# A change to a kernel

A Trainium2 kernel in Tile. Each change is traced through the code before it is run; then its result is given, and at the end why.

## The inputs

From the reference program:

~~~python
D_MODEL = 2048
BATCH = 1
SEQ = 512
DEPTH = 2
HEAD_DIM = 64
MIX_WIDTH = D_MODEL // 4
BRANCH_W = MIX_WIDTH // 2
N_HEADS = BRANCH_W // HEAD_DIM
N_IN_PARTS = 8
ROPE_THETA = 10000.0
DIL_PAIRS = ((128, 1), (512, 4), (2048, 16))
DIL_STEPS = 128
MOBA_BLOCK = 256
MOBA_TOPK = 3
DIFF_HEAD_DIM = HEAD_DIM // 2
Q_BLOCK = 128
RMS_EPS = 1e-6
N_ODD = DEPTH // 2
kernel_name = "hybrid_dilated_moba_diff_stickbreak"
_drawn_inputs = setup_inputs
def setup_inputs(seed: int = 0) -> dict:
    key = jax.random.key(seed)
    ks = jax.random.split(key, 8)
    x = jax.random.normal(ks[0], (BATCH, SEQ, D_MODEL), jnp.float32)
    norm_g = 1.0 + 0.02 * jax.random.normal(ks[1], (DEPTH, D_MODEL), jnp.float32)
    w_in = jax.random.normal(ks[2], (DEPTH, D_MODEL, N_IN_PARTS * BRANCH_W), jnp.float32) * D_MODEL ** -0.5
    w_out = jax.random.normal(ks[3], (DEPTH, MIX_WIDTH, D_MODEL), jnp.float32) * MIX_WIDTH ** -0.5
    diff_lam = 0.1 * jax.random.normal(ks[4], (N_ODD, 4, DIFF_HEAD_DIM), jnp.float32)
    diff_subln_g = 1.0 + 0.02 * jax.random.normal(ks[5], (N_ODD, HEAD_DIM), jnp.float32)
    final_norm_g = 1.0 + 0.02 * jax.random.normal(ks[6], (D_MODEL,), jnp.float32)
    return {"x": x, "norm_g": norm_g, "w_in": w_in, "w_out": w_out,
            "diff_lam": diff_lam, "diff_subln_g": diff_subln_g,
            "final_norm_g": final_norm_g}
def setup_inputs(seed=0):
    import zlib
    import numpy as np
    out = dict(_drawn_inputs(seed))
    spreads = {}
    factors = {'norm_g': 3.974, 'diff_lam': 5.062, 'diff_subln_g': 89.246, 'final_norm_g': 21.604}
    for name, (base, spread) in spreads.items():
        noise = np.random.default_rng([zlib.crc32(name.encode()), seed]).standard_normal(out[name].shape)
        drawn = base * np.exp(spread * noise) if base else spread * noise
        out[name] = __import__('jax').numpy.asarray(drawn.astype(out[name].dtype))
    for name, factor in factors.items():
        out[name] = (out[name] * factor).astype(out[name].dtype)
    return out
~~~

## The kernel

This version passes the check below.

~~~python
import math
from contextlib import ExitStack
import numpy as np
import ml_dtypes
import concourse.bass as bass
import concourse.tile as tile
import concourse.bacc as bacc
from concourse import mybir
from concourse.bass_utils import run_bass_kernel_spmd
F32 = mybir.dt.float32
F32R = mybir.dt.float32r
BF = mybir.dt.bfloat16
I32 = mybir.dt.int32
AF = mybir.ActivationFunctionType
OP = mybir.AluOpType
S = 512
D = 2048
KT = D // 128
NT = S // 128
HD = 64
EPS = 1e-6
NEG = -1e30
LAMBDA_INIT = 0.8 - 0.6 * math.exp(-0.3)
SWAP16 = [(i + 16) % 32 for i in range(32)]
OFF = [0, 512, 896, 1152]
WID = [512, 384, 256, 128]
QOFF = [0, 128, 384, 768]
UNITS = 40
class Body:
    def __init__(self, ctx, tc, a):
        self.tc = tc
        self.nc = tc.nc
        self.a = a
        pool = lambda n, b, **k: ctx.enter_context(tc.tile_pool(name=n, bufs=b, **k))
        self.cp = pool("consts", 1)
        self.hp = pool("h", 1)
        self.wp = pool("w", 3)
        self.ap = pool("attn", 1)
        self.sp = pool("small", 4)
        self.ps = pool("ps", 1, space=bass.MemoryType.PSUM)
        self.dp = pool("spill", 1, space=bass.MemoryType.DRAM)
        self.raw = {}
        self.whi = {}
        self.wlo = {}
        self.nload = 0
        self.nsplit = 0
        self.gh = 0
    def bank(self, tag, name):
        n = {"acc": 2, "s": 3, "t": 2, "o": 1}[tag]
        return self.ps.tile([128, 512], F32, tag=tag, bufs=n, name=name)
    def consts(self):
        nc, a, cp = self.nc, self.a, self.cp
        def load(n, dt=F32, eng=None):
            t = cp.tile(list(a[n].shape), dt, name=n)
            (eng or nc.scalar).dma_start(t, a[n])
            return t
        self.g = load("gcols")
        self.ident = load("ident")
        self.mask_a = load("mask_a", BF)
        self.cnt_a = load("cnt_a", BF)
        self.mask_c = load("mask_c", BF)
        self.keep_d = load("keep_d", BF)
        self.negd = load("negd", BF)
        self.identb = load("identb", BF)
        tri = self.tmp("trif")[:, :256]
        nc.scalar.dma_start(tri, a["tri"])
        self.tri = cp.tile([128, 256], F32R, name="tri_r")
        nc.vector.tensor_copy(self.tri, tri)
        self.blk = load("blk")
        self.ones = cp.tile([128, 1], F32, name="ones")
        nc.vector.memset(self.ones, 1.0)
        self.sg = load("sg")
        dl = load("dlam")
        pr = cp.tile([128, 2, 32], F32, name="lam_pr")
        sm = cp.tile([128, 2], F32, name="lam_sm")
        for i in range(2):
            nc.vector.scalar_tensor_tensor(pr[:, i], dl[:, 2 * i], 1.0, dl[:, 2 * i + 1],
                                           op0=OP.mult, op1=OP.mult, accum_out=sm[:, i:i + 1])
        ex = cp.tile([128, 2], F32, name="lam_ex")
        nc.scalar.activation(ex, sm, AF.Exp)
        self.neglam = cp.tile([128, 1], F32, name="neglam")
        nc.vector.tensor_tensor(self.neglam, ex[:, 1:2], ex[:, 0:1], op=OP.subtract)
        nc.vector.tensor_scalar(self.neglam, self.neglam, -LAMBDA_INIT, None, op0=OP.add)
        self.sgc = cp.tile([128, 1], F32, name="sgc")
        nc.vector.tensor_scalar(self.sgc, self.sg, 1.0 - LAMBDA_INIT, None, op0=OP.mult)
    def load_unit(self):
        u = self.nload
        if u >= 2 * UNITS:
            return
        self.nload += 1
        t = self.wp.tile([128, 1024], F32, tag="raw", bufs=3, name="raw")
        self.nc.sync.dma_start(t, self.a["w"][u])
        self.raw[u] = t
    def split_half(self):
        u, half = divmod(self.nsplit, 2)
        if u >= 2 * UNITS:
            return
        self.nsplit += 1
        if half == 0:
            self.whi[u] = self.wp.tile([128, 1024], F32R, tag="whi", bufs=2, name="whi")
            self.wlo[u] = self.wp.tile([128, 1024], F32R, tag="wlo", bufs=2, name="wlo")
        w = slice(512 * half, 512 * half + 512)
        t, h, l = self.raw[u][:, w], self.whi[u][:, w], self.wlo[u][:, w]
        self.nc.scalar.activation(h, t, AF.Copy)
        self.nc.vector.tensor_tensor(l, t, h.bitcast(F32), op=OP.subtract)
    def tick(self, lead=2):
        while self.nload < min(self.gh // 2 + 4, 2 * UNITS):
            self.load_unit()
        while self.nsplit < min(self.gh + 1 + lead, 4 * UNITS):
            self.split_half()
        self.gh += 1
    def mm3(self, out, lh, ll, rh, rl, first, last):
        mm = self.nc.tensor.matmul
        mm(out, lhsT=lh, rhs=rh, start=first, stop=False)
        mm(out, lhsT=lh, rhs=rl, start=False, stop=False)
        mm(out, lhsT=ll, rhs=rh, start=False, stop=last)
    def rstd(self, ss, n, mul, add=None):
        nc = self.nc
        t = lambda nm, dt=F32: self.sp.tile([128, n], dt, name=nm, tag=f"{nm}{n}", bufs=2)
        v, b, y, nv, q = t("rs_v"), t("rs_b", I32), t("rs_y", I32), t("rs_n"), t("rs_q")
        if add is None:
            nc.vector.tensor_scalar(v, ss, mul, EPS, op0=OP.mult, op1=OP.add)
        else:
            nc.vector.scalar_tensor_tensor(v, ss, mul, add, op0=OP.mult, op1=OP.add)
        nc.vector.tensor_scalar(b, v.bitcast(I32), 1, None, op0=OP.logical_shift_right)
        nc.vector.tensor_scalar(y, b, -1.0, float(0x5F3759DF), op0=OP.mult, op1=OP.add)
        nc.vector.tensor_scalar(nv, v, -0.5, None, op0=OP.mult)
        yf = y.bitcast(F32)
        r = self.sp.tile([128, n], F32, name="rs_r", tag=f"rs_r{n}", bufs=2)
        for i in range(3):
            nc.vector.tensor_tensor(q, yf, yf, op=OP.mult)
            nc.vector.tensor_tensor(q, q, nv, op=OP.mult)
            nc.vector.scalar_tensor_tensor(r, q, 1.5, yf, op0=OP.add, op1=OP.mult)
            yf = r
        return r
    def new_h(self, l):
        self.HH = self.hp.tile([128, KT, S], F32R, tag="HH", name=f"hh{l}")
        self.HL = self.hp.tile([128, KT, S], F32R, tag="HL", name=f"hl{l}")
        self.ss = self.ap.tile([128, S], F32, tag="ss", name=f"ss{l}")
    def make_h(self, x, l, kt):
        nc = self.nc
        g = self.g[:, l, kt:kt + 1]
        nc.scalar.activation(self.HH[:, kt], x, AF.Copy, scale=g)
        nc.vector.scalar_tensor_tensor(self.HL[:, kt], x, g, self.HH[:, kt].bitcast(F32),
                                       op0=OP.mult, op1=OP.subtract)
        self.square(x, kt)
    def square(self, x, kt):
        nc = self.nc
        sq = self.tmp("sq")
        nc.scalar.activation(sq, x, AF.Square)
        if kt == 0:
            nc.gpsimd.tensor_copy(self.ss, sq)
        else:
            nc.gpsimd.tensor_tensor(self.ss, self.ss, sq, op=OP.add)
    def load_x(self, src, kt):
        x = self.tmp("xr")
        self.nc.sync.dma_start(x, src[kt])
        return x
    def stats(self):
        p = self.bank("o", "ssp")
        for t in range(NT):
            self.nc.tensor.matmul(p[:, t:t + 1], lhsT=self.ss[:, 128 * t:128 * t + 128], rhs=self.ones,
                                  start=True, stop=True)
        self.rcol = self.rstd(p[:, :NT], NT, 1.0 / D)
    def replicate(self):
        p = self.bank("t", "rep")
        for t in range(NT):
            self.nc.tensor.transpose(p[:, 128 * t:128 * t + 128],
                                     self.rcol[:, t:t + 1].to_broadcast([128, 128]), self.ident)
        self.R = self.ap.tile([128, S], F32, tag="R", bufs=1, name="R")
        self.nc.scalar.activation(self.R, p, AF.Copy)
    def tables(self, l):
        nc = self.nc
        t = self.ap.tile([128, 2, S], F32, tag="rope", name="rope")
        nc.sync.dma_start(t, self.a["rope"][l])
        self.cosr, self.sinr = t[:, 0], t[:, 1]
        nc.vector.tensor_tensor(self.cosr, self.cosr, self.R, op=OP.mult)
        nc.vector.tensor_tensor(self.sinr, self.sinr, self.R, op=OP.mult)
    def v_unit_half(self, u, half, kt):
        h, l = self.whi[u], self.wlo[u]
        w = slice(512 * half, 512 * half + 512)
        for t in range(NT):
            ts = slice(128 * t, 128 * t + 128)
            self.mm3(self.vps[t], self.HH[:, kt, ts], self.HL[:, kt, ts], h[:, w], l[:, w],
                     kt == 0, kt == KT - 1)
    def v_evac(self):
        nc = self.nc
        self.V = self.ap.tile([128, NT, 8, 2, HD], F32R, tag="V", name="V")
        for t in range(NT):
            src = self.vps[t].rearrange("p (h d) -> p h d", d=HD)
            r = self.rcol[:, t:t + 1]
            nc.scalar.activation(self.V[:, t, :, 0], src, AF.Copy, scale=r)
            nc.vector.scalar_tensor_tensor(self.V[:, t, :, 1], src, r, self.V[:, t, :, 0].bitcast(F32),
                                           op0=OP.mult, op1=OP.subtract)
    def chunk_half(self, u, half):
        h, l = self.whi[u], self.wlo[u]
        second = u % 2
        if not second and half == 0:
            self.acc = self.bank("acc", "acc")
        for j in range(4 * half, 4 * half + 4):
            kt = 8 * second + j
            w = slice(128 * j, 128 * j + 128)
            self.mm3(self.acc, h[:, w], l[:, w], self.HH[:, kt], self.HL[:, kt], kt == 0, kt == KT - 1)
    def tmp(self, name):
        return self.ap.tile([128, S], F32, tag="tmp", bufs=7, name=name)
    def rope(self, acc):
        nc = self.nc
        c, s, h = self.tmp("rc"), self.tmp("rs"), self.tmp("rh")
        nc.vector.tensor_tensor(s, acc, self.sinr, op=OP.mult)
        nc.vector.tensor_tensor(c, acc, self.cosr, op=OP.mult)
        nc.vector.stream_shuffle(h, s, SWAP16)
        nc.gpsimd.tensor_tensor(c, c, h, op=OP.add)
        return c
    def stack2(self, st, src, two):
        nc = self.nc
        for i in range(2):
            p = slice(64 * i, 64 * i + 64)
            o = slice(64 - 64 * i, 128 - 64 * i)
            if two:
                a, b = 2 * i, 2 * i + 1
                nc.scalar.activation(st[p, a], src[p], AF.Copy)
                nc.vector.tensor_tensor(st[p, b], src[p], st[p, a].bitcast(F32), op=OP.subtract)
                nc.gpsimd.dma_start(st[o, a], st[p, b])
                nc.gpsimd.dma_start(st[o, b], st[p, a])
            else:
                a = 4 + i
                nc.scalar.activation(st[p, a], src[p], AF.Copy)
                nc.vector.tensor_tensor(st[o, a], src[p], st[p, a].bitcast(F32), op=OP.subtract)
    def stack4(self, st, src, key):
        nc = self.nc
        z = 4 * key
        hi, lo = self.tmp("hi"), self.tmp("lo")
        sf = st.bitcast(F32)
        nc.scalar.activation(hi.bitcast(F32R), src, AF.Copy)
        nc.vector.tensor_tensor(lo.bitcast(F32R), src, hi, op=OP.subtract)
        for i in range(4):
            p = slice(32 * i, 32 * i + 32)
            nc.sync.dma_start(sf[0:32, z + i], hi[p])
            nc.sync.dma_start(sf[32:64, z + i], lo[p])
        if key:
            nc.gpsimd.dma_start(sf[64:96, z:z + 4], sf[32:64, z:z + 4])
            nc.gpsimd.dma_start(sf[96:128, z:z + 4], sf[0:32, z:z + 4])
        else:
            nc.gpsimd.dma_start(sf[64:128, z:z + 4], sf[0:64, z:z + 4])
    def softmax(self, prob, m, den, sm, qk, mask, scale, counts):
        nc = self.nc
        b01, b2, b3 = (self.bank("s", f"s{i}") for i in range(3))
        place = {0: b01[:, 0:128], 1: b01[:, 128:384], 2: b2[:, :384], 3: b3}
        for t in (3, 2, 0, 1):
            qk(place[t], t)
        for t in (3, 2, 0, 1):
            n = 128 * (t + 1)
            p = prob[:, QOFF[t]:QOFF[t] + n]
            nc.vector.tensor_tensor_reduce(p, place[t], mask[:, 512 - n:], -scale, 3e38,
                                           OP.add, OP.min, m[:, t:t + 1])
            kw = {} if counts else dict(accum_out=den[:, t:t + 1])
            nc.scalar.activation(p, p, AF.Exp, bias=m[:, t:t + 1], scale=-1.0, **kw)
        if counts:
            for t in (3, 2, 0, 1):
                n = 128 * (t + 1)
                p = prob[:, QOFF[t]:QOFF[t] + n]
                nc.vector.scalar_tensor_tensor(p, p, 1.0, self.cnt_a[:, 512 - n:], op0=OP.mult, op1=OP.mult,
                                               accum_out=den[:, t:t + 1])
    def cols(self, name):
        t = self.sp.tile([128, 4], F32, name=name, tag=name)
        return t
    def ab_head(self, br, h, Q, mask, counts):
        nc = self.nc
        st = {}
        i = h % 2
        def qk(out, t):
            n = 128 * (t + 1)
            for arr in range(2):
                nc.tensor.matmul(out, lhsT=Q[:, 2 * i + arr, 128 * t:128 * t + 128], rhs=Q[:, 4 + i, :n],
                                 start=arr == 0, stop=arr == 1)
        def s1():
            prob = st["p"] = self.ap.tile([128, 1280], F32, tag="prob", bufs=2, name="prob")
            m, den = self.cols("m"), self.cols("den")
            self.softmax(prob, m, den, None, qk, mask, 0.125, counts)
            nc.vector.reciprocal(den, den)
            for t in (3, 2, 1, 0):
                p = prob[:, QOFF[t]:QOFF[t] + 128 * (t + 1)]
                nc.vector.tensor_scalar(p, p, den[:, t:t + 1], None, op0=OP.mult)
        steps = [s1] + self.tail_steps(st, 4 * br + h)
        return steps
    def c_head(self, h, Q):
        nc = self.nc
        st = {}
        def sub(j):
            i = (2 * h + j) % 4
            def qk(out, t):
                n = 128 * (t + 1)
                nc.tensor.matmul(out, lhsT=Q[:, i, 128 * t:128 * t + 128], rhs=Q[:, 4 + i, :n],
                                 start=True, stop=True)
            prob = st["p" if j == 0 else "p1"] = self.ap.tile(
                [128, 1280], F32, tag="prob", bufs=2, name="prob")
            if j == 0:
                if h % 2 == 0:
                    self.den[h // 2] = self.sp.tile([128, 4, 2], F32, name="den2", tag="den2")
                st["d0"] = den = self.den[h // 2][:, :, h % 2]
            else:
                st["d1"] = den = self.cols("den")
            self.softmax(prob, self.cols("m"), den, None, qk, self.mask_c, 1.0 / math.sqrt(32.0), False)
        def comb():
            p0, p1, d0, d1 = st["p"], st["p1"], st["d0"], st["d1"]
            nc.vector.reciprocal(d1, d1)
            nc.vector.scalar_tensor_tensor(d1, d1, self.neglam[:, 0:1], d0, op0=OP.mult, op1=OP.mult)
            for t in (3, 2, 1, 0):
                s = slice(QOFF[t], QOFF[t] + 128 * (t + 1))
                nc.vector.scalar_tensor_tensor(p0[:, s], p1[:, s], d1[:, t:t + 1], p0[:, s],
                                               op0=OP.mult, op1=OP.add)
        return [lambda: sub(0), lambda: sub(1), comb] + self.tail_steps(st, h)
    def new_pt(self, st):
        t = self.ap.tile([128, 2, 1280], F32R, tag="pt", bufs=2, name="pt")
        st["h"], st["l"] = t[:, 0], t[:, 1]
    def tail_steps(self, st, vh):
        nc = self.nc
        def tr(c, bank, col):
            for t in range(c, NT):
                nc.tensor.transpose(bank[:, col + 128 * (t - c):col + 128 * (t - c) + 128],
                                    st["p"][:, QOFF[t] + 128 * c:QOFF[t] + 128 * c + 128], self.ident)
        def evac(src, o, w):
            h, l = st["h"][:, o:o + w], st["l"][:, o:o + w]
            nc.scalar.activation(h, src, AF.Copy)
            nc.vector.tensor_tensor(l, src, h.bitcast(F32), op=OP.subtract)
        def t1():
            self.new_pt(st)
            for c in range(2):
                b = self.bank("t", "pt")
                tr(c, b, 0)
                evac(b[:, :WID[c]], OFF[c], WID[c])
        def t2():
            b = self.bank("t", "pt")
            tr(2, b, 0)
            tr(3, b, 256)
            evac(b[:, :384], OFF[2], 384)
        return [t1, t2, lambda: self.pv(st, vh)]
    def pv(self, st, vh):
        nc = self.nc
        b = self.bank("o", "ops")
        for c in range(NT):
            for k in "hl":
                nc.tensor.matmul(b[:, 128 * c:], lhsT=self.V[:, c, vh], rhs=st[k][:, OFF[c]:OFF[c] + WID[c]],
                                 start=c == 0 and k == "h", stop=c == NT - 1 and k == "l")
        i = vh % 2
        if i == 0:
            self.O[vh // 2] = self.ap.tile([128, S], F32, tag="opair", bufs=4, name="opair")
        o = self.O[vh // 2]
        p = slice(64 * i, 64 * i + 64)
        q = slice(64 - 64 * i, 128 - 64 * i)
        t = self.tmp("ot")
        nc.scalar.activation(t[p], b[q], AF.Copy)
        nc.vector.tensor_tensor(o[p], b[p], t[p], op=OP.add)
    def d_head(self, h, Q):
        nc = self.nc
        st = {}
        i = h % 2
        def d1():
            nc.scalar.preload_act_table_set("natural_log_exp_and_others")
            st["z"] = [self.bank("s", "z") for _ in range(3)] + [self.bank("t", "z")]
            spt = self.ap.tile([128, 2, 1280], F32R, tag="pt", bufs=2, name="spt")
            st["sh"], st["sl"] = spt[:, 0], spt[:, 1]
            sp = e = self.ap.tile([128, 1280], F32, tag="prob", bufs=2, name="spe")
            for c in (3, 2, 1, 0):
                z = st["z"][c]
                for arr in range(2):
                    nc.tensor.matmul(z[:, :WID[c]], lhsT=Q[:, 2 * i + arr, 128 * c:128 * c + 128],
                                     rhs=Q[:, 4 + i, 128 * c:], start=arr == 0, stop=arr == 1)
            for cs in ((3, 2, 1), (0,)):
                full = slice(OFF[cs[-1]], OFF[cs[0]] + WID[cs[0]])
                sl = {c: slice(OFF[c], OFF[c] + WID[c]) for c in cs}
                for c in cs:
                    nc.scalar.activation(e[:, sl[c]], st["z"][c][:, :WID[c]], AF.Abs)
                nc.scalar.activation(e[:, full], e[:, full], AF.Exp, scale=-1.0)
                nc.scalar.activation(e[:, full], e[:, full], AF.Ln, bias=1.0)
                for c in cs:
                    nc.vector.scalar_tensor_tensor(sp[:, sl[c]], st["z"][c][:, :WID[c]], 0.0, e[:, sl[c]],
                                                   op0=OP.max, op1=OP.add)
                    dg = slice(OFF[c], OFF[c] + 128)
                    nc.vector.tensor_tensor(sp[:, dg], sp[:, dg], self.keep_d, op=OP.mult)
            for full in (slice(512, 1280), slice(0, 512)):
                nc.scalar.activation(st["sh"][:, full], sp[:, full], AF.Copy)
                nc.vector.tensor_tensor(st["sl"][:, full], sp[:, full], st["sh"][:, full].bitcast(F32),
                                        op=OP.subtract)
        def d2():
            self.new_pt(st)
            at = self.ap.tile([128, 1280], F32, tag="prob", bufs=2, name="at")
            mm = nc.tensor.matmul
            for c in (3, 2, 1, 0):
                z = st["z"][c]
                mm(z[:, :128], lhsT=self.identb, rhs=self.negd, start=False, stop=False, skip_group_check=True)
                for e in range(c, NT):
                    w = self.tri[:, 0:128] if e == c else self.tri[:, 128:256]
                    for k in ("sh", "sl"):
                        mm(z[:, 128 * (e - c):WID[c]], lhsT=w, rhs=st[k][:, OFF[e]:OFF[e] + WID[e]],
                           start=False, stop=e == NT - 1 and k == "sl", skip_group_check=True)
                s = slice(OFF[c], OFF[c] + WID[c])
                nc.scalar.activation(at[:, s], z[:, :WID[c]], AF.Exp)
                nc.scalar.activation(st["h"][:, s], at[:, s], AF.Copy)
                nc.vector.tensor_tensor(st["l"][:, s], at[:, s], st["h"][:, s].bitcast(F32), op=OP.subtract)
        return [d1, d2, lambda: self.pv(st, 4 + h)]
    def gate(self, acc, pr):
        nc = self.nc
        g, t = self.tmp("gr"), self.tmp("gt")
        nc.vector.scalar_tensor_tensor(g, acc, 0.5, self.R, op0=OP.mult, op1=OP.mult)
        nc.scalar.activation(t, g, AF.Tanh)
        G = self.tmp("G")
        nc.vector.scalar_tensor_tensor(G, t, 1.0, g, op0=OP.add, op1=OP.mult)
        self.G[pr] = G
    def y_pair(self, pr):
        nc = self.nc
        y = self.tmp("y")
        nc.vector.tensor_tensor(y, self.O[pr], self.G[pr], op=OP.mult)
        nc.scalar.activation(self.YH[:, pr], y, AF.Copy)
        nc.vector.tensor_tensor(self.YL[:, pr], y, self.YH[:, pr].bitcast(F32), op=OP.subtract)
    def subln(self, pr):
        nc = self.nc
        st = {}
        def a():
            sq = self.tmp("osq")
            nc.scalar.activation(sq, self.O[pr], AF.Square)
            p = self.bank("t", "msp")
            for t in range(NT):
                nc.tensor.matmul(p[:, 2 * t:2 * t + 2], lhsT=sq[:, 128 * t:128 * t + 128], rhs=self.blk,
                                 start=True, stop=True)
            den = self.den[pr].rearrange("p a b -> p (a b)")
            d2 = self.sp.tile([128, 8], F32, name="d2", tag="d2")
            nc.vector.scalar_tensor_tensor(d2, den, EPS, den, op0=OP.mult, op1=OP.mult)
            st["r"] = self.rstd(p[:, :2 * NT], 2 * NT, 1.0 / HD, d2)
        def b():
            p = self.bank("t", "msr")
            rb = self.tmp("rb").rearrange("p (a b) -> p a b", b=HD)
            nc.vector.tensor_copy(rb, st["r"].unsqueeze(2).to_broadcast([128, 8, HD]))
            for t in range(NT):
                nc.tensor.transpose(p[:, 128 * t:128 * t + 128],
                                    rb[:, 2 * t:2 * t + 2].rearrange("p a b -> p (a b)"), self.ident)
            o = self.O[pr]
            nc.vector.scalar_tensor_tensor(o, p, self.sgc[:, 0:1], o, op0=OP.mult, op1=OP.mult)
        return [a, b]
    def outproj(self, l, xsrc, evac):
        nc = self.nc
        u0 = l * UNITS + 32
        xs = {}
        for dc in range(16):
            if dc == 0:
                for k in range(3):
                    xs[k] = self.load_x(xsrc, k)
            u, half = u0 + dc // 2, dc % 2
            self.tick()
            if dc + 3 < 16:
                xs[dc + 3] = self.load_x(xsrc, dc + 3)
            acc = self.bank("acc", "oacc")
            h = self.whi[u].rearrange("p (e d) -> p e d", e=4)
            lo = self.wlo[u].rearrange("p (e d) -> p e d", e=4)
            for e in range(4):
                w = slice(128 * half, 128 * half + 128)
                self.mm3(acc, h[:, e, w], lo[:, e, w], self.YH[:, e], self.YL[:, e], e == 0, e == 3)
            evac(dc, acc, xs.pop(dc))
    def layer(self, l):
        u0 = l * UNITS
        self.vps = [self.bank("s", "v") for _ in range(3)] + [self.bank("t", "v")]
        for kt in range(KT):
            self.tick()
            if l == 0 and kt + 2 < KT:
                self.make_h(self.x0.pop(kt + 2), 0, kt + 2)
                if kt + 5 < KT:
                    self.x0[kt + 5] = self.load_x(self.a["xt"], kt + 5)
            self.v_unit_half(u0 + kt // 2, kt % 2, kt)
        self.O, self.G, self.den = {}, {}, {}
        todo = {}
        at = lambda hu, f, prio=0: todo.setdefault(hu, []).append((prio, f))
        at(1, self.stats)
        at(1, self.v_evac)
        at(2, self.replicate)
        at(2, lambda: self.tables(l))
        st = {}
        def done_chunk(ci, hu, acc):
            if ci < 8:
                br, pr, isk = ci // 4, (ci // 2) % 2, ci % 2
                if not isk:
                    st[br, pr] = self.ap.tile([128, 8, S], F32R, tag="st", bufs=2, name="st")
                if l == 1 and br == 1:
                    t = self.tmp("dq")
                    self.nc.vector.scalar_tensor_tensor(t, acc, 1.0 if isk else 0.125, self.R,
                                                        op0=OP.mult, op1=OP.mult)
                    two = isk
                else:
                    t = self.rope(acc)
                    two = not isk
                if l == 1 and br == 0:
                    at(hu + 1, lambda: self.stack4(st[br, pr], t, isk), 2)
                else:
                    at(hu + 1, lambda: self.stack2(st[br, pr], t, two), 2)
            else:
                self.gate(acc, ci - 8)
        def start_head(b, br, h):
            def run():
                Q = st[br, h // 2]
                if l == 0:
                    steps = self.ab_head(br, h, Q, self.mask_c if br else self.mask_a, br == 0)
                    pos = [0, 3, 4, 5]
                elif br == 0:
                    steps = self.c_head(h, Q)
                    pos = [0, 2, 3, 5, 6, 7]
                else:
                    steps = self.d_head(h, Q)
                    pos = [0, 3, 5]
                at(b, steps[0], 1)
                for p, s in zip(pos[1:], steps[1:]):
                    at(b + p, s)
            return run
        for hh in range(8):
            b = 12 + 4 * hh
            at(b - 1, start_head(b, hh // 4, hh % 4))
        if l == 1:
            for pr in range(2):
                s = self.subln(pr)
                at(25 + 8 * pr, s[0])
                at(27 + 8 * pr, s[1])
        def ynew():
            y = self.ap.tile([128, 8, S], F32R, tag="st", bufs=2, name="y")
            self.YH, self.YL = y[:, 0:4], y[:, 4:8]
        at(36, ynew)
        for pr in range(4):
            at(37 + 4 * pr if pr < 3 else 48, lambda pr=pr: self.y_pair(pr))
        for hu in range(49):
            if hu < 48:
                self.tick()
            if hu % 4 == 0 and hu > 0:
                at(hu, lambda acc=self.acc: done_chunk(hu // 4 - 1, hu, acc), 2 if hu < 48 else -1)
            for _, f in sorted(todo.pop(hu, []), key=lambda e: e[0]):
                f()
            if hu < 48:
                u = u0 + 8 + hu // 2
                self.chunk_half(u, hu % 2)
    def run(self):
        nc = self.nc
        self.x0 = {}
        for kt in range(2):
            self.x0[kt] = self.load_x(self.a["xt"], kt)
            self.load_unit()
        for kt in range(2, 5):
            self.x0[kt] = self.load_x(self.a["xt"], kt)
        self.consts()
        self.new_h(0)
        for kt in range(2):
            self.make_h(self.x0.pop(kt), 0, kt)
        self.layer(0)
        x1d = self.dp.tile([KT, 128, S], F32, name="x1d")
        self.new_h(1)
        def evac0(dc, acc, xr):
            x1 = self.tmp("x1")
            nc.vector.tensor_tensor(x1, acc, xr, op=OP.add)
            nc.sync.dma_start(x1d[dc], x1)
            self.make_h(x1, 1, dc)
        self.outproj(0, self.a["xt"], evac0)
        self.layer(1)
        X2 = self.hp.tile([128, KT, S], F32, tag="HH", name="x2")
        self.ss = self.ap.tile([128, S], F32, tag="ss", name="ssf")
        def evac1(dc, acc, xr):
            nc.vector.tensor_tensor(X2[:, dc], acc, xr, op=OP.add)
            self.square(X2[:, dc], dc)
        self.outproj(1, x1d, evac1)
        self.stats()
        self.replicate()
        for dc in range(KT):
            eng = nc.vector
            eng.scalar_tensor_tensor(X2[:, dc], X2[:, dc], self.g[:, 2, dc:dc + 1], self.R,
                                     op0=OP.mult, op1=OP.mult)
            (nc.sync if dc % 2 else nc.scalar).dma_start(self.a["out"][dc], X2[:, dc])
def _tables(half, rep):
    inv = (np.float32(10000.0) ** (-np.arange(half, dtype=np.float32) / np.float32(half))).astype(np.float32)
    ang = (np.arange(S, dtype=np.float32)[:, None] * inv[None, :]).astype(np.float32)
    cos, sin = np.cos(ang).astype(np.float32), np.sin(ang).astype(np.float32)
    c, s = [], []
    for p in range(128):
        q = (p // 32) % (half // 16)
        f = 16 * q + p % 16
        c.append(cos[:, f])
        s.append(sin[:, f] if p % 32 < 16 else -sin[:, f])
    return np.ascontiguousarray(np.stack(c)), np.ascontiguousarray(np.stack(s))
def _consts():
    cosab, sinab = _tables(32, 0)
    cosc, sinc = _tables(16, 0)
    q = np.arange(128)[:, None]
    j = np.arange(512)[None, :] - 384
    dist = q - j
    cnt = ((dist <= 128).astype(np.float32) + (dist % 4 == 0) + (dist % 16 == 0)) * (dist >= 0)
    mask_a = np.where(cnt > 0, 0.0, NEG).astype(ml_dtypes.bfloat16)
    mask_c = np.where(dist >= 0, 0.0, NEG).astype(ml_dtypes.bfloat16)
    s = np.arange(128)[:, None]
    t = np.arange(128)[None, :]
    keep = (t > s).astype(ml_dtypes.bfloat16)
    negd = np.where(t > s, 0.0, NEG).astype(ml_dtypes.bfloat16)
    tri = np.concatenate([-(s >= t).astype(np.float32), -np.ones((128, 128), np.float32)], axis=1)
    blk = np.zeros((128, 2), np.float32)
    blk[:64, 0] = 1
    blk[64:, 1] = 1
    return dict(ident=np.eye(128, dtype=np.float32), identb=np.eye(128).astype(ml_dtypes.bfloat16),
                rope=np.stack([np.stack([cosab, sinab], 1), np.stack([cosc, sinc], 1)]),
                cnt_a=cnt.astype(ml_dtypes.bfloat16),
                mask_a=mask_a, mask_c=mask_c, keep_d=keep, negd=negd, tri=tri, blk=blk)
def _weights(w_in, w_out):
    perm = np.concatenate([np.arange(0, 16), np.arange(32, 48), np.arange(16, 32), np.arange(48, 64)])
    pairs = [np.concatenate([64 * h + perm for h in (2 * p, 2 * p + 1)]) for p in range(2)]
    plain = [np.arange(128 * p, 128 * p + 128) for p in range(2)]
    out = np.empty((2, UNITS, 128, 1024), w_in.dtype)
    for l in range(2):
        w = w_in[l]
        v = np.concatenate([w[:, 512:768], w[:, 1536:1792]], axis=1)
        out[l, 0:8] = v.reshape(8, 2, 128, 512).transpose(0, 2, 1, 3).reshape(8, 128, 1024)
        cols = []
        for br in range(2):
            for p in range(2):
                sel = pairs[p] if l == 0 else plain[p]
                cols += [1024 * br + sel, 1024 * br + 256 + sel]
        for br in range(2):
            for p in range(2):
                cols.append(1024 * br + 768 + plain[p])
        for i, c in enumerate(cols):
            out[l, 8 + 2 * i:10 + 2 * i] = w[:, c].reshape(2, 8, 128, 128).transpose(0, 2, 1, 3).reshape(2, 128, 1024)
        out[l, 32:40] = w_out[l].reshape(4, 128, 8, 256).transpose(2, 1, 0, 3).reshape(8, 128, 1024)
    return out.reshape(2 * UNITS, 128, 1024)
_PROG = {}
def _build(ins):
    nc = bacc.Bacc("TRN2", target_bir_lowering=False, num_devices=1)
    a = {n: nc.dram_tensor(n, v.shape, mybir.dt.from_np(v.dtype), kind="ExternalInput").ap()
         for n, v in ins.items()}
    a["out"] = nc.dram_tensor("out_0_dram", (KT, 128, S), F32, kind="ExternalOutput").ap()
    with tile.TileContext(nc) as tc, ExitStack() as ctx:
        body = Body(ctx, tc, a)
        ctx.enter_context(tc.manual_schedule())
        body.run()
    return nc
def kernel(x, norm_g, w_in, w_out, diff_lam, diff_subln_g, final_norm_g):
    x, norm_g, w_in, w_out = (np.asarray(v) for v in (x, norm_g, w_in, w_out))
    diff_lam, diff_subln_g, final_norm_g = (np.asarray(v) for v in (diff_lam, diff_subln_g, final_norm_g))
    ins = _consts()
    ins["xt"] = np.ascontiguousarray(x[0].T).reshape(KT, 128, S)
    ins["w"] = _weights(w_in, w_out)
    g = np.stack([norm_g[0], norm_g[1], final_norm_g])
    ins["gcols"] = np.ascontiguousarray(g.reshape(3, KT, 128).transpose(2, 0, 1))
    ins["dlam"] = np.ascontiguousarray(np.broadcast_to(diff_lam[0][None], (128, 4, 32)))
    ins["sg"] = np.concatenate([diff_subln_g[0], diff_subln_g[0]]).reshape(128, 1)
    nc = _build(ins)
    r = run_bass_kernel_spmd(nc, [ins], core_ids=[0])
    out = r.results[0]["out_0_dram"]
    return np.ascontiguousarray(out.reshape(D, S).T).reshape(1, S, D)
~~~

## The check

Each version is built for the chip and then run in the instruction-level simulator with its race detector on. The run must end, and the outputs must be finite and agree with the reference within bounds. A version can fail by a data race, a semaphore race, a deadlock, NaN or inf, wrong values, a read of memory that it has not written, or a refusal by the build. The simulator fills memory that was never written with NaN and refuses most reads of bytes that still belong to an earlier tile. Tile gives a tile its slot at its first write; tiles of one tag take their slots in the order in which the code first writes them, while other ready work may be reordered; a deadlock over slots is found when the kernel is built.

## Change 1, to the kernel above

~~~diff
--- before.py
+++ after.py
@@ -59,13 +59,8 @@
         self.mask_a = load("mask_a", BF)
         self.cnt_a = load("cnt_a", BF)
         self.mask_c = load("mask_c", BF)
-        self.keep_d = load("keep_d", BF)
         self.negd = load("negd", BF)
         self.identb = load("identb", BF)
-        tri = self.tmp("trif")[:, :256]
-        nc.scalar.dma_start(tri, a["tri"])
-        self.tri = cp.tile([128, 256], F32R, name="tri_r")
-        nc.vector.tensor_copy(self.tri, tri)
         self.blk = load("blk")
         self.ones = cp.tile([128, 1], F32, name="ones")
         nc.vector.memset(self.ones, 1.0)
@@ -236,7 +231,7 @@
         for i in range(4):
             p = slice(32 * i, 32 * i + 32)
             nc.sync.dma_start(sf[0:32, z + i], hi[p])
-            nc.sync.dma_start(sf[32:64, z + i], lo[p])
+            nc.gpsimd.dma_start(sf[32:64, z + i], lo[p])
         if key:
             nc.gpsimd.dma_start(sf[64:96, z:z + 4], sf[32:64, z:z + 4])
             nc.gpsimd.dma_start(sf[96:128, z:z + 4], sf[0:32, z:z + 4])
@@ -357,48 +352,32 @@
         i = h % 2
         def d1():
             nc.scalar.preload_act_table_set("natural_log_exp_and_others")
-            st["z"] = [self.bank("s", "z") for _ in range(3)] + [self.bank("t", "z")]
-            spt = self.ap.tile([128, 2, 1280], F32R, tag="pt", bufs=2, name="spt")
-            st["sh"], st["sl"] = spt[:, 0], spt[:, 1]
-            sp = e = self.ap.tile([128, 1280], F32, tag="prob", bufs=2, name="spe")
-            for c in (3, 2, 1, 0):
-                z = st["z"][c]
+            b01, b2, b3 = (self.bank("s", f"z{k}") for k in range(3))
+            z = st["z"] = {0: b01[:, 0:128], 1: b01[:, 128:384], 2: b2[:, :384], 3: b3}
+            e = st["e"] = self.ap.tile([128, 1280], F32, tag="prob", bufs=2, name="spe")
+            for t in (3, 2, 0, 1):
                 for arr in range(2):
-                    nc.tensor.matmul(z[:, :WID[c]], lhsT=Q[:, 2 * i + arr, 128 * c:128 * c + 128],
-                                     rhs=Q[:, 4 + i, 128 * c:], start=arr == 0, stop=arr == 1)
-            for cs in ((3, 2, 1), (0,)):
-                full = slice(OFF[cs[-1]], OFF[cs[0]] + WID[cs[0]])
-                sl = {c: slice(OFF[c], OFF[c] + WID[c]) for c in cs}
-                for c in cs:
-                    nc.scalar.activation(e[:, sl[c]], st["z"][c][:, :WID[c]], AF.Abs)
-                nc.scalar.activation(e[:, full], e[:, full], AF.Exp, scale=-1.0)
-                nc.scalar.activation(e[:, full], e[:, full], AF.Ln, bias=1.0)
-                for c in cs:
-                    nc.vector.scalar_tensor_tensor(sp[:, sl[c]], st["z"][c][:, :WID[c]], 0.0, e[:, sl[c]],
-                                                   op0=OP.max, op1=OP.add)
-                    dg = slice(OFF[c], OFF[c] + 128)
-                    nc.vector.tensor_tensor(sp[:, dg], sp[:, dg], self.keep_d, op=OP.mult)
-            for full in (slice(512, 1280), slice(0, 512)):
-                nc.scalar.activation(st["sh"][:, full], sp[:, full], AF.Copy)
-                nc.vector.tensor_tensor(st["sl"][:, full], sp[:, full], st["sh"][:, full].bitcast(F32),
-                                        op=OP.subtract)
+                    nc.tensor.matmul(z[t], lhsT=Q[:, 2 * i + arr, 128 * t:128 * t + 128],
+                                     rhs=Q[:, 4 + i, :128 * (t + 1)], start=arr == 0, stop=False)
+                nc.tensor.matmul(z[t][:, 128 * t:], lhsT=self.identb, rhs=self.negd, start=False, stop=True)
+            groups = [(b3, slice(768, 1280)), (b2[:, :384], slice(384, 768)), (b01[:, :384], slice(0, 384))]
+            for zz, w in groups:
+                nc.scalar.activation(e[:, w], zz, AF.Abs)
+                nc.scalar.activation(e[:, w], e[:, w], AF.Exp, scale=-1.0)
+                nc.scalar.activation(e[:, w], e[:, w], AF.Ln, bias=1.0)
+                nc.vector.scalar_tensor_tensor(e[:, w], zz, 0.0, e[:, w], op0=OP.max, op1=OP.add)
         def d2():
-            self.new_pt(st)
-            at = self.ap.tile([128, 1280], F32, tag="prob", bufs=2, name="at")
-            mm = nc.tensor.matmul
-            for c in (3, 2, 1, 0):
-                z = st["z"][c]
-                mm(z[:, :128], lhsT=self.identb, rhs=self.negd, start=False, stop=False, skip_group_check=True)
-                for e in range(c, NT):
-                    w = self.tri[:, 0:128] if e == c else self.tri[:, 128:256]
-                    for k in ("sh", "sl"):
-                        mm(z[:, 128 * (e - c):WID[c]], lhsT=w, rhs=st[k][:, OFF[e]:OFF[e] + WID[e]],
-                           start=False, stop=e == NT - 1 and k == "sl", skip_group_check=True)
-                s = slice(OFF[c], OFF[c] + WID[c])
-                nc.scalar.activation(at[:, s], z[:, :WID[c]], AF.Exp)
-                nc.scalar.activation(st["h"][:, s], at[:, s], AF.Copy)
-                nc.vector.tensor_tensor(st["l"][:, s], at[:, s], st["h"][:, s].bitcast(F32), op=OP.subtract)
-        return [d1, d2, lambda: self.pv(st, 4 + h)]
+            e, z = st["e"], st["z"]
+            p = st["p"] = self.ap.tile([128, 1280], F32, tag="prob", bufs=2, name="at")
+            for t in (3, 2, 1, 0):
+                n = 128 * (t + 1)
+                w = slice(QOFF[t], QOFF[t] + n)
+                ew, pw = e[:, w], p[:, w]
+                nc.vector.tensor_tensor_scan(pw[:, ::-1], self.ones.to_broadcast([128, n]), ew[:, ::-1], 0.0,
+                                             op0=OP.mult, op1=OP.add)
+                nc.vector.tensor_tensor(pw, z[t], pw, op=OP.subtract)
+                nc.scalar.activation(pw, pw, AF.Exp)
+        return [d1, d2] + self.tail_steps(st, 4 + h)
     def gate(self, acc, pr):
         nc = self.nc
         g, t = self.tmp("gr"), self.tmp("gt")
@@ -504,19 +483,19 @@
                     pos = [0, 2, 3, 5, 6, 7]
                 else:
                     steps = self.d_head(h, Q)
-                    pos = [0, 3, 5]
+                    pos = [0, 1, 4, 5, 6]
                 at(b, steps[0], 1)
                 for p, s in zip(pos[1:], steps[1:]):
                     at(b + p, s)
             return run
         for hh in range(8):
-            b = 12 + 4 * hh
+            b = 12 + 4 * hh if l == 0 else (14, 17, 21, 25, 29, 33, 37, 41)[hh]
             at(b - 1, start_head(b, hh // 4, hh % 4))
         if l == 1:
             for pr in range(2):
                 s = self.subln(pr)
-                at(25 + 8 * pr, s[0])
-                at(27 + 8 * pr, s[1])
+                at(28 + 8 * pr, s[0])
+                at(31 + 8 * pr, s[1])
         def ynew():
             y = self.ap.tile([128, 8, S], F32R, tag="st", bufs=2, name="y")
             self.YH, self.YL = y[:, 0:4], y[:, 4:8]
@@ -590,16 +569,14 @@
     mask_c = np.where(dist >= 0, 0.0, NEG).astype(ml_dtypes.bfloat16)
     s = np.arange(128)[:, None]
     t = np.arange(128)[None, :]
-    keep = (t > s).astype(ml_dtypes.bfloat16)
-    negd = np.where(t > s, 0.0, NEG).astype(ml_dtypes.bfloat16)
-    tri = np.concatenate([-(s >= t).astype(np.float32), -np.ones((128, 128), np.float32)], axis=1)
+    negd = np.where(t < s, 0.0, NEG).astype(ml_dtypes.bfloat16)
     blk = np.zeros((128, 2), np.float32)
     blk[:64, 0] = 1
     blk[64:, 1] = 1
     return dict(ident=np.eye(128, dtype=np.float32), identb=np.eye(128).astype(ml_dtypes.bfloat16),
                 rope=np.stack([np.stack([cosab, sinab], 1), np.stack([cosc, sinc], 1)]),
                 cnt_a=cnt.astype(ml_dtypes.bfloat16),
-                mask_a=mask_a, mask_c=mask_c, keep_d=keep, negd=negd, tri=tri, blk=blk)
+                mask_a=mask_a, mask_c=mask_c, negd=negd, blk=blk)
 def _weights(w_in, w_out):
     perm = np.concatenate([np.arange(0, 16), np.arange(32, 48), np.arange(16, 32), np.arange(48, 64)])
     pairs = [np.concatenate([64 * h + perm for h in (2 * p, 2 * p + 1)]) for p in range(2)]
~~~

### Trace

1. The diff, hunk by hunk.
 - `consts`: drops `keep_d`, `tri`, `trif` (one tag `tmp` tile).
 - `stack4`: the `lo` copies move from the sync to the gpsimd queue.
 - `d_head`: scores in three `s` banks with `softmax`'s layout, `negd` added in the score group, softplus in place in a `prob` tile, suffix sum by `tensor_tensor_scan` instead of `tri` matmuls, then `tail_steps`.
 - `layer`: `pos` for d becomes [0, 1, 4, 5, 6]; layer 1 bases become 14, 17, 21, 25, 29, 33, 37, 41; `subln` at 28/31 and 36/39.
 - `_consts`: `negd` becomes 0 where t < s; `keep`, `tri` gone.

2. Removed names. `keep_d` and `self.tri` were used only in the old `d_head`; both uses are removed. `blk`, `negd`, `identb` are still loaded. `self.ones` is memset in `consts` before any head. Closed.

3. `stack4` queue. `sf[32:64, z + i]` is written from gpsimd, and `sf[64:96, z:z + 4]` is then copied from `sf[32:64, ...]` on gpsimd. The Trainium skill's DMA page says that two DMAs on one queue are not ordered and that the completion semaphore is needed. The accesses are tile accesses, so Tile's RAW tracking puts that wait in. `hi` and `lo` are plain `tmp` tiles with no cast in the DMA (F32 view to F32). Closed.

4. PSUM in d1. `z` is {0: b01[:, 0:128], 1: b01[:, 128:384], 2: b2[:, :384], 3: b3}. For t=3 two matmuls write 512 columns, then `negd` adds to 384:512 with `stop=True`. Does t=1's `start=True` in b01 harm t=0? The order is 3, 2, 0, 1; group 0 has all three matmuls issued before t=1 clears the bank's bits, and clearing leaves data alone. For t=0 `z[0][:, 0:]` is 128 wide, for t=1 128:256 of the 256-wide slice, for t=2 256:384. The stop on a narrower range has the form of `pv`, whose last matmul covers `b[:, 384:]`. Every column that the groups read, b3 0:512, b2 0:384, b01 0:384, is written. Closed.

5. Arithmetic of softplus. For a masked element z is about -1e30: Abs gives 1e30, Exp with scale -1 gives 0, Ln with bias 1 gives 0, max(z, 0) + 0 is 0. So masked elements add 0 to the sum without `keep_d`. Then z minus sum is about -1e30 and Exp gives 0. No NaN arises.

6. The scan. `pw[:, ::-1]`, ones broadcast to [128, n], `ew[:, ::-1]`, initial 0, mult then add: state = 1 * state + e, from the last column down. This is an inclusive suffix sum along the free dimension. Inputs are SBUF at partition 0, the output is a distinct `prob` tile. The subtraction has one PSUM input, `z[t]`, and one SBUF input. Legal by the VectorE one-PSUM-input rule. The Trainium skill does not say how a reversed slice is built; step ±1 appears among the perf-mode conditions, so a negative step is expressible. No failure shown.

7. What is on partitions? The suffix sum runs along the free dimension, `negd` is 0 where free t < partition s, and `tail_steps` transposes `p` as for the other heads. So partitions must be queries and columns keys.
 Question: does `lhsT=Q[:, 2 * i + arr, 128 * t:...]` hold queries? `cols += [1024 * br + sel, 1024 * br + 256 + sel]` puts q at even ci and k at odd ci, so `isk = ci % 2` is right. For l=1, br=1 the code has `1.0 if isk else 0.125` and `two = isk`. `stack2` with `two` true writes slots `2 * i`, `2 * i + 1`, otherwise `4 + i`. So for d heads slots 0 to 3 hold K and slots 4, 5 hold Q.
 For `ab_head`, `two = not isk`, so there slots 0 to 3 hold Q and the same matmul form gives [query, key].
 The old d code had K as lhsT on purpose: `rhs=Q[:, 4 + i, 128 * c:]` took queries at or after key block c, and old `negd` kept t > s with s the key.
 No hunk changes `two = isk`. The new code therefore computes z[t][s, j] = k_(128t+s) . q_j / 8 for j up to the end of block t, and uses it as the score of query 128t+s with key j. The score matrix is transposed.

8. Example: row 1 should weigh key 0 by a function of q_1 . k_0; the code uses k_1 . q_0. These are independent projections of x, so values differ at order one. With `norm_g` scaled by 3.974, q and k have spread about 4 and the score a spread of about 16 over 64 dimensions, so the stick-breaking weights change altogether. Everything stays finite: exp of z minus a sum that includes softplus(z) never exceeds 1.

9. Is the damage visible? Branch c is scaled by `diff_subln_g` near 89 times 0.644, about 57; branch d output is about the size of V, a few units. An error of several percent of the mixture reaches `outproj` and the output, far above what hi/lo split matmuls are built to leave.

10. Slots of `prob`, bufs=2. Head c0: b=14, comb at 17, t2 at 20. Head c1: sub0 at 17 takes p1's slot after comb (prio 0 before 1); sub1 at 19 needs c0's `p`, still read by t2 at 20. The DVE write waits on PE transposes that follow in code. At 19 `t1` of c0 was queued first, `chunk_half(19)` uses halves split two ticks ahead, and at 20 t2 needs only a `t` bank already evacuated. PE reaches it, so no cycle. The first `tick` similarly loads raw unit 3 into three slots before unit 0 is split.

11. Head c3: b=25, t2 at 31. d0: d1 at 29 takes p1's slot; d2 at 30 needs `p` of c3, released after t2 at 31. In todo[31] `subln` b was inserted first: `rb` by VectorE, then transposes into a `t` bank, then t2. Is there a cycle? With VectorE held strictly in code order, the scan would wait for t2, t2 stand behind b's transposes, and those wait for `rb` behind the scan. But `rb` depends only on `st["r"]` from hu 28 and a `tmp` slot; it is ready work that may go ahead of the scan, and then b's transposes and t2 follow in tag order. So the cycle holds only if `manual_schedule` forbids that reordering, which is not printed. Possible, not certain.

12. Later heads. d1 of head 5 at 33 takes `e` of head 4, free after d2 at 30; its d2 at 34 follows head 4's t2 at 34, inserted earlier. `st` slots: st[1,1] first written at 29, the last c read is at 27; y at 37, st[1,0] last read at 33. `pv` of hh=7 is at 47, `y_pair(3)` at 48. `subln` at 28 follows pv at 24, at 36 follows 32, and `y_pair(1)` at 41 follows 39. Closed.

13. Weighing. The swapped operands of step 7 are certain on every schedule that runs to the end, with finite wrong output. The slot cycle of step 11 would come earlier but depends on a reordering rule that is not printed. The forecast is wrong values from d heads that treat keys as queries, with a deadlock as the second possibility.

Verdict before the run: it gives wrong values (chance of passing: 3 in 100).

### Result

The version deadlocked.

~~~text
DeadlockException: Deadlock detected!
Tile raw_3692 (needed by I-3693, InstDMACopy from kernel.py::87) is waiting for a slot of tag 'raw' (without tag= or offset=, a tile's tag is its name) of pool 'w' (bufs=3); all of that tag's slots are held by raw_3433, raw_3503, raw_3619.
Tile at_3639 (needed by I-3640, InstTensorScalarPtr from kernel.py::376) is waiting for a slot of tag 'prob' of pool 'attn' (bufs=2); all of that tag's slots are held by prob_3396, spe_3578.
If the tiles on a line above must be live at the same time, raise bufs= for their tag or give some of them another tag.
  line 622, in kernel: nc = _build(ins)
  line 607, in _build: with tile.TileContext(nc) as tc, ExitStack() as ctx:
~~~

## Trying a fix

Step 11's slot cycle: at_3639 is the d2 tile, prob_3396 head c3's `p`, spe_3578 d0's `e`; the stalled load raw_3692 follows. The first `subln` b must come after `t2`, so it moves. Step 7's swapped stacks, hidden by the build error, are mended through `two`.

~~~diff
--- before.py
+++ after.py
@@ -463,5 +463,5 @@
                     self.nc.vector.scalar_tensor_tensor(t, acc, 1.0 if isk else 0.125, self.R,
                                                         op0=OP.mult, op1=OP.mult)
-                    two = isk
+                    two = not isk
                 else:
                     t = self.rope(acc)
@@ -496,5 +496,5 @@
                 s = self.subln(pr)
                 at(28 + 8 * pr, s[0])
-                at(31 + 8 * pr, s[1])
+                at(32 + 8 * pr, s[1])
         def ynew():
             y = self.ap.tile([128, 8, S], F32R, tag="st", bufs=2, name="y")
~~~

At 31 `t2` of c3 is now the first work: its `t` bank was evacuated ahead of the scan, so the transposes release `p` and the scan runs. `subln` b at 32 and 40 still precedes `y_pair` at 37 and 41. With queries in slots 0 to 3, `negd`, the scan and `tail_steps` agree on the layout. The remaining risk is another hidden fault, such as a group check on the narrower `negd` matmul; it seems small. Chance of passing: 86 in 100.

The patched version passed the check.

The run confirms both edits together, though the patched version was not run on a chip. The patch cures the slot cycle and keeps the rest of the change; no run tested either edit alone. "Must" is too strong: `d2` one half-unit later, after `t2`, would also do. "First work" is false: `self.tick()` precedes it. That `raw_3692` follows was inferred. Moving `b` from 39 to 40 looks unneeded: `t2` precedes `d2` at 38.

## Why change 1 failed

The deciding rule joins two orders: when all slots of its tag are held, a tile's first write waits for the last access, read or write, to one of them, and where the waiting engine keeps code order, that access may not stand behind work that the waiting engine has yet to issue. The first is Tile's slot rule; that VectorE keeps code order here is inferred from the runs. Before the change c3's `t2` was at 30 and the first `d2` at 31.

The second fault's rule: `lhsT` supplies the output's partitions, so query rows need Q in slots 0 to 3.

On a chip. The build stops while the instructions are being ordered, so no program exists and nothing reaches a chip.

The trace in hindsight. Step 11 left its cycle at "Possible, not certain" because the copy to `rb` might "go ahead of the scan". The runs suggest that under the printed `ctx.enter_context(tc.manual_schedule())` it does not: the build stopped with `b` ahead of `t2`, and the patched version, with `b` at 32, passed.

Step 13's ranking was off: it weighed wrong values, which need a program that runs, above a cycle that stops the build first.

Step 7's swapped operands follow from `two = isk`. No run had that fault alone; the patched version stores the d heads' queries in slots 0 to 3 and passes. Steps 10 and 12 agree with the code on recount in their slot orders.

To carry over. When a change makes a step allocate a tile of a tag whose slots are all live, find the last access that frees one; if that access comes later in the code, check under `manual_schedule` whether it, or anything ahead of it on its engine, needs work queued behind the waiting instruction.
